# A change to a kernel

A Trainium2 kernel in raw Bass. Each change is traced through the code before it is run; then its result is given, and at the end why.

## The inputs

From the reference program:

~~~python
D_MODEL = 1024
BATCH = 1
SEQ = 512
DEPTH = 1
HEAD_DIM = 64
NSA_HEADS = 8
NSA_KV_HEADS = 2
NSA_REP = NSA_HEADS // NSA_KV_HEADS
CMP_LEN = 32
CMP_STRIDE = 16
CMP_HIDDEN = 256
SLC_LEN = 64
SLC_COUNT = 16
WINDOW = 512
DSA_HEADS = 8
KV_LATENT = 128
IDX_HEADS = 8
IDX_DIM = 64
IDX_TOPK_MAX = 256
N_HEADS_TOTAL = NSA_HEADS + DSA_HEADS
MIX_WIDTH = N_HEADS_TOTAL * HEAD_DIM
N_BUCKETS = 32
BUCKET_EXACT = 16
BUCKET_MAX_DIST = 128
N_EXPERTS = 32
TOP_K = 4
D_EXPERT = D_MODEL
SWIGLU_LIMIT = 7.0
SWIGLU_ALPHA = 1.702
MOE_BLOCK = 128
Q_BLOCK = 128
SLC_Q_BLOCK = 32
FORCE_SCORE = 1e4
LN_EPS = 1e-5
RMS_EPS = 1e-6
DEEPNORM_ALPHA = (2 * DEPTH) ** 0.25
DEEPNORM_BETA = (8 * DEPTH) ** -0.25
IN_COLS = sum(IN_SPLITS)
kernel_name = 'hybrid_nsa_dsa_moe_deepnorm_block'
~~~

The reference program's inputs, by name, type and shape:

~~~text
x: float32 [1, 512, 1024]
c: float32 [1, 1024]
w_ada: float32 [1, 1024, 6144]
b_ada: float32 [1, 6144]
w_in: float32 [1, 1024, 2528]
cmp_k_pos: float32 [1, 32, 64]
cmp_k_w1: float32 [1, 2048, 256]
cmp_k_w2: float32 [1, 256, 64]
cmp_v_pos: float32 [1, 32, 64]
cmp_v_w1: float32 [1, 2048, 256]
cmp_v_w2: float32 [1, 256, 64]
ckv_gain: float32 [1, 128]
kidx_gain: float32 [1, 64]
kidx_bias: float32 [1, 64]
w_uk: float32 [1, 8, 128, 64]
w_uv: float32 [1, 8, 128, 64]
nsa_out_gain: float32 [1, 512]
dsa_out_gain: float32 [1, 512]
rel_bias: float32 [32, 16]
w_out: float32 [1, 1024, 1024]
ln1_gain: float32 [1, 1024]
ln1_bias: float32 [1, 1024]
w_router: float32 [1, 1024, 32]
b_router: float32 [1, 32]
w_gate: float32 [1, 32, 1024, 1024]
b_gate: float32 [1, 32, 1024]
w_up: float32 [1, 32, 1024, 1024]
b_up: float32 [1, 32, 1024]
w_down: float32 [1, 32, 1024, 1024]
b_down: float32 [1, 32, 1024]
ln2_gain: float32 [1, 1024]
ln2_bias: float32 [1, 1024]
~~~

## The kernel

This version passes the check below. Parts that the changes do not touch are left out, as marked.

~~~python
import math
from contextlib import ExitStack
import concourse.bass as bass
import numpy as np
from concourse import mybir
T = 512
D = 1024
P = 128
QT = T // P
KC = D // P
DH = 64
NH = 8
NG = 2
CMP_LEN, CMP_STRIDE = 32, 16
NCMP = (T - CMP_LEN) // CMP_STRIDE + 1
LC = CMP_LEN * DH // P
FH = 256
TOPK_KEYS = min(256, T // 4)
NE = 32
TOPK_EXP = 4
BIG = 1e30
ALPHA = 2 ** 0.25
N_BUCKETS = 32
EW = 1024
MW = 896
IN_COLS = 2528
W_IN_MOVES = [(896, 2048, 128), (1152, 2176, 152), (1816, 2328, 128), (2456, 2456, 72), (1944, 1536, 512)]
# ... lines 28 to 30 left out
QN, KCC, VCC, KSC, KWC, QD, QI, NAT = 0, 512, 640, 768, 896, 1024, 1536, 2048
NATW = 480
N_VS, N_VW, N_GATE, N_CKV, N_KI, N_WI = 0, 128, 256, 280, 408, 472
SLC, WIN, DSA = 0, 1, 2
STEPS = [(b, p, q) for p in range(4) for q in range(QT) for b in (SLC, WIN)]
STEPS += [(DSA, p, q) for p in range(4, NH) for q in range(QT)]
NS = len(STEPS)
CP = 32
NKK = 56
GT = 32
NX = 128
NXL = NX + 4
NOWHERE = 4096
C_ID, C_TRI, C_IOTA, C_CMASK, C_CAUS, C_TV, C_W = 0, 128, 256, 384, 512, 640, 644
M_J, M_IOTA, M_TIE, M_THR, M_K, M_PAR, M_E, M_W = 0, 1, 33, 66, 82, 210, 338, 339
FIRST_A, FIRST_B = 0, 1
RATE, LEAD, AFTER = 0.72, -0.5, 0.5
CHOSEN_FIRST, CHOSEN = 4, 20
STEP, NONE_LEFT, OUT, LEFT = 256.0, 128.0, -6000.0, 8192.0
def build_layer(nc, a, out):
    f32, bf16, i32, u32 = mybir.dt.float32, mybir.dt.bfloat16, mybir.dt.int32, mybir.dt.uint32
    ALU, ACT, AX = mybir.AluOpType, mybir.ActivationFunctionType, mybir.AxisListType
    ds = bass.ds
    ctx = ExitStack()
    with ctx:
        def sb(name, shape, dt=f32):
            return ctx.enter_context(nc.sbuf_tensor(name, shape, dt))
        def sem(name):
            return ctx.enter_context(nc.semaphore(name))
# ... lines 60 to 68 left out
        def part(first, *shape):
            n = 1
            for s in shape:
                n *= s
            v = att[:, first:first + n]
            if len(shape) == 2:
                v = v.rearrange("p (a b) -> p a b", a=shape[0])
            return v
        qnT = part(0, 4, T)
        kcT, vcT, ksT, kwT = (part(2048 + 512 * n, T) for n in range(4))
# ... lines 79 to 92 left out
        X = pa[:, 2048:4096].rearrange("p (s g t) -> p s g t", s=2, g=NG)
        PT = ringf[:, 16384:19456].rearrange("p (u h n) -> p u h n", u=3, h=2)
# ... lines 95 to 132 left out
        sel_s = ringf[:, 21504:23040].rearrange("p (q t) -> p q t", q=3)
        E_sb = ringf[0:16, 21504:21504 + EW]
        selm = ringf[:, 23040:23808].bitcast(bf16).rearrange("p (q t) -> p q t", q=3)
        ada_bias = ringf[:, 20480:21504].rearrange("p (u n) -> p u n", u=4)
        rst, msq, rtmp = small[:, 580:584], small[:, 584:588], small[:, 588:592]
        ones = ringf[:, 24096:24224]
        cone = ringf[:, 24320:24576].bitcast(bf16)
        banks = ctx.enter_context(nc.psum_tensor("banks", [P, 8, 512], f32))
        bank = [banks[:, n, :] for n in range(8)]
        YB = [(bank[m], bank[n]) for m, n in ((7, 0), (1, 2), (3, 4), (1, 2))]
        XB = [(bank[m], bank[n]) for m, n in ((4, 5), (6, 7), (2, 3), (4, 5))]
        e_d = nc.dram_tensor("bias_by_distance", (16, EW), f32).ap()
        w_out = ringf[:, 8192:16384].rearrange("p (k n) -> p k n", k=KC)
        ada_ring = [ringf[:, n * 4096:(n + 1) * 4096].rearrange("p (k n) -> p k n", k=KC) for n in range(4)]
        ada_half = ada_ring + ada_ring
        rows = [att[:, n * D:(n + 1) * D] for n in (0, 1, 2, 3, 6)]
        g1r, sc2r, sh2r, ln1g, ln1b = rows[0:5]
        ln2g, ln2b = arena[:, 24, :], arena[:, 25, :]
        x1 = xn
        yt = ringf[:, 16384:18432].rearrange("p (u n) -> p u n", u=2)
        h2 = ringf[:, 18432:20480].rearrange("p (u n) -> p u n", u=2)
        h2T = [v.rearrange("p (k t) -> p k t", k=KC) for v in (ringf[:, 20480:21504], hTf[:, 0:1024], hTf[:, 1024:2048], ringf[:, 20480:21504])]
        ada_part = ringf[:, 22016:22784].rearrange("p (u n) -> p u n", u=3)
        w_rt = ringf[:, 23808:24064].rearrange("p (k e) -> p k e", k=KC)
        b_rt = ringf[:, 24064:24096]
        ms = master[:, :, :].rearrange("p a b -> p (a b)")
        cb = cbias[:, :, :].rearrange("p a b -> p (a b)")
        TG = cb[:, 0:198].bitcast(bf16).rearrange("p (q e n) -> p q e n", q=QT, n=3)
        posr = cb[:, 200:332].rearrange("p (q n) -> p q n", q=QT)
        moe_cst = cb[:, 332:365]
        iota4 = moe_cst[:, M_IOTA:M_IOTA + GT].unsqueeze(1).to_broadcast([P, 4, GT])
        TGk = cb[:, 365:377].bitcast(bf16).rearrange("p (q n) -> p q n", q=QT)
        ends_i = cb[:, 445:448].bitcast(i32)
        slot_tok, backv, warm = cb[:, 409:410], cb[:, 410:411], cb[:, 411:412]
        land_i, item_i = ([ms[:, 400 * v + c:400 * v + c + w].bitcast(i32) for v in range(2)] for c, w in ((0, NX + 2), (136, NXL)))
        perm_i, done_i, done7_i, base_i = ([ms[:, 400 * v + c:400 * v + c + NE].bitcast(i32) for v in range(2)] for c in (272, 304, 336, 368))
        G2 = cst[:, 256:512]
        lnst = misc[:, 768:816].rearrange("p (q n) -> p q n", q=QT)
        lnmv = misc[:, 816:824].rearrange("p (q n) -> p q n", q=QT)
        lnr = misc[:, 824:832].rearrange("p (n q) -> p n q", q=QT)
        val = misc[:, 832:840].rearrange("p (n v) -> p n v", v=2)
        held = misc[:, 840:846].rearrange("p (n v) -> p n v", v=2)
        idx_g, idx_s = misc[:, 846:847].bitcast(u32), misc[:, 847:848].bitcast(u32)
        lg, sel, eq4, cum4, ex4 = (ringf[:, 21504 + 128 * n:21632 + 128 * n].rearrange("p (q e) -> p q e", q=QT) for n in range(5))
        fresh = ringf[:, 23568:23696].rearrange("p (q e) -> p q e", q=QT)
        selb = ringf[:, 22144:22208].bitcast(bf16).rearrange("p (q e) -> p q e", q=QT)
        m8 = ringf[:, 22208:22240].rearrange("p (q n) -> p q n", q=QT)
        rsm = ringf[:, 22240:22272].rearrange("p (n q) -> p n q", q=QT)
        tc = ringf[0:NE, 22272:22272 + M_W - M_TIE]
        tie, thr = tc[:, 0:33], tc[:, M_THR - M_TIE:M_THR - M_TIE + 16]
        kth, parity = tc[:, M_K - M_TIE:M_K - M_TIE + NX], tc[:, M_PAR - M_TIE:M_PAR - M_TIE + NX]
        ecol = tc[:, M_E - M_TIE:M_E - M_TIE + 1]
        steps = ringf[0:NE, 22592:23120].rearrange("p (e k) -> p e k", k=16)
        n33, key = ringf[0:NE, 23120:23153], ringf[0:NE, 23160:23193]
        tA, tB, tC = (ringf[0:NE, 23200 + 32 * n:23232 + 32 * n] for n in range(3))
        ccol = [ringf[0:NE, 23296 + n:23297 + n] for n in range(24)]
        other_row, curve = (ringf[0:NE, 22592 + 64 * n:22624 + 64 * n] for n in range(2))
        gap_row, chosen_row, square_row, rises = (cst[0:NE, 512 + NE * n:544 + NE * n] for n in range(4))
        nearest, taken = misc[0:NE, 800:801], misc[0:NE, 801:802]
        second2, rest2, size2, place2, before2, start2, ending2, order2, start1, moved = (misc[0:NE, 802 + n:803 + n] for n in range(10))
        kth7, parity7 = (banks[0:NE, 7, 128 * n:128 * n + 128] for n in range(2))
        place7, part7, ident7 = (banks[0:NE, 7, 256 + NE * n:288 + NE * n] for n in range(3))
        size_row = cb[0:NE, 413:445]
        starts2 = misc[0:NE, 768:800]
        items2 = identb[0:NE, :]
        loads2, diag2 = (cb[0:NE, 377 + 16 * n:393 + 16 * n].bitcast(bf16) for n in range(2))
        cols2, one2 = cb[0:NE, 198:200].bitcast(bf16), cb[0:NE, 412:413].bitcast(bf16)
        trib = identb
        gcl = cst[:, 0:256]
        sig, ucl = (bank[n][:, 0:256] for n in (5, 6))
        yb, xg = (misc[:, 256 * n:256 * n + 256] for n in range(2))
        hTe = misc[:, 512:768].rearrange("p (k t) -> p k t", k=KC)
        brow = ms[:, 0:1536].rearrange("p (b n) -> p b n", b=2)
        actT = ms[:, 1536:1792].rearrange("p (q c t) -> p q c t", q=4, c=2)
        OH = ms[:, 1792:2048].bitcast(bf16).rearrange("p (q n) -> p q n", q=QT)
        def GU(b, k, m):
            return arena[:, 24 * b + 2 * k + m, :]
        def DN(b, q, c):
            return arena[:, 24 * b + 16 + 2 * q + c, :]
        acc = ringf[:, 0:4096].rearrange("p (q n) -> p q n", q=QT)
        ft = ringf[:, 4096:8192].rearrange("p (q n) -> p q n", q=QT)
        ada_d = nc.dram_tensor("conditioning", (3, D), f32).ap()
        h2_d = nc.dram_tensor("moe_input", (4 * T, D // 4), f32).ap()
        acc_d = nc.dram_tensor("moe_output", (4 * T, D // 4), f32).ap()
        h2_rows = h2_d.rearrange("(t j) n -> t (j n)", j=4)
        acc_rows = acc_d.rearrange("(t j) n -> t (j n)", j=4)
        bias_d = nc.dram_tensor("expert_bias", (4 * NE, 768), f32).ap()
        bias_rows_d = bias_d.rearrange("(e j) n -> e j n", j=4)
        loads = {}
        def loaded(name):
            if name not in loads:
                loads[name] = sem("ld_" + name)
            return loads[name]
        chain_s = {k: sem("own_" + k) for k in ("dve", "act", "pool")}
        s_bias = sem("bias_table_ready")
# ... lines 228 to 300 left out
        NPJ = len(proj)
        def w_in_part(col):
            return 0 if col >= NAT else 1 if col >= QI else 4 if col >= QD else 2 if col >= KCC else 3
        def last_step(p):
            return 8 * p + 7 if p < 4 else 4 * p + 19
        def bias_rows(p):
            return (p, p + 4) if p < 4 else (2 * p, 2 * p + 1)
        def half_of(h):
            return slice(h * DH, (h + 1) * DH)
        def index_bank(n):
            return 4 if n % 2 == (n >= 8) else 6
        def pj_scale(i):
            return -0.125 if (i >= 12) else None
        def pj_wait(eng, i):
            if i < 8:
                eng.wait_ge(s_pev[i % 2], i // 2 + 1)
            else:
                eng.wait_ge(s_pev[1], i - 3)
# ... lines 319 to 321 left out
        def _(sp):
            def load(name, dst, src):
                sp.dma_start(dst, src).then_inc(loaded(name), 16)
            def row_load(n, src):
                dst = rows[n] if n < 5 else arena[:, 19 + n, :]
                load("rows", dst, src.to_broadcast([P, D]))
            def ada_load(n):
                c0 = (2, 2, 4, 4, 3, 3, 5, 5)[n] * D + (n % 2) * 512
                load(f"ada{n // 2}", ada_half[n], a["w_ada"][0, :, c0:c0 + 512].rearrange("(k p) n -> p k n", p=P))
# ... lines 331 to 364 left out
            def masters(p):
                for half in range(2):
                    skewed = bass.AP(tensor=e_d.tensor, offset=bias_rows(p)[half] * EW + MW - T, ap=[[1, P], [1, T]])
                    load(f"master{p % 2}", master[:, 2 * (p % 2) + half, :], skewed)
            def masters_after(p):
                sp.wait_ge(s_ttr, 2 * last_step(p) + 2)
                masters(p + 2)
# ... lines 372 to 390 left out
            for n, c in enumerate((2, 4, 3, 5)):
                for j in range(4):
                    c0 = c * D + 256 * j
                    load("ada_bias", ada_bias[32 * j:32 * j + 32, n, :], a["b_ada"][:, c0:c0 + 256].to_broadcast([32, 256]))
            sp.wait_ge(s_sel, 3)
            load("w_rt", w_rt, a["w_router"][0].rearrange("(k p) n -> p k n", p=P))
# ... lines 397 to 406 left out
            def row_of(first, n):
                return first + n if type(first) is int else ds(first + n, 1)
            def gate_up_load(k, e, first, m):
                dst = arena[:, row_of(first, 2 * k + m), :]
                if type(first) is not int:
                    dst = dst.rearrange("p a n -> p (a n)")
                src = a["w_up" if m else "w_gate"][0, e].rearrange("a (p k) n -> k p (a n)", k=KC)[k]
                sp.dma_start(dst, src).then_inc(s_wg[k], 16)
            def down_load(q, e, first, ready=None):
                rows2 = slice(first + 16 + 2 * q, first + 18 + 2 * q) if type(first) is int else ds(first + (16 + 2 * q), 2)
                src = a["w_down"][0, e].rearrange("a (p q c) n -> q p (a c) n", q=4, c=2)[q]
                sp.dma_start(arena[:, rows2, :], src).then_inc(s_wd[q] if ready is None else ready, 16)
            def bias_load(sem_, c0, c1, e, b):
                dst = brow[1:P:GT, b, c0:c1]
                if type(b) is not int:
                    dst = dst.rearrange("p a n -> p (a n)")
                sp.dma_start(dst, bias_rows_d[e, :, c0:c1].rearrange("a j n -> (a j) n")).then_inc(sem_, 16)
# ... lines 424 to 450 left out
            def second(k):
                if k < 4:
                    sp.wait_ge(s_wg[k], 32)
                for m in range(2):
                    gate_up_load(k, eB, 24, m)
            for k in (2, 4, 5, 6, 7):
                second(k)
            def rows_out(q):
                sp.wait_ge(s_h2, q + 1)
                sp.dma_start(h2_rows[q * P:(q + 1) * P, :], h2[:, q % 2, :]).then_inc(s_h2st[q % 2], 16)
                sp.wait_ge(s_x1, q + 1)
                sp.dma_start(acc_rows[q * P:(q + 1) * P, :], x1[:, q, :]).then_inc(s_zst, 16)
# ... lines 463 to 563 left out
            def link(ins):
                own[0] += 1
                ins.then_inc(chain_s["pool"], 1)
                pool.wait_ge(chain_s["pool"], own[0])
# ... lines 568 to 605 left out
            def gather(ready, free):
                pool.wait_ge(s_idx, ready)
                if free is not None:
                    pool.wait_ge(s_xe, free)
                pool.sem_inc(s_past, 1)
                pool.indirect_dma_start(xg, None, h2_d, bass.IndirectOffsetOnAxis(ap=idx_g, axis=0),
                                        bounds_check=4 * T - 1, oob_is_err=False).then_inc(s_g, 16)
            def nowhere(before):
                if before:
                    pool.wait_ge(s_sc, 16 * before)
                pool.indirect_dma_start(acc_d, bass.IndirectOffsetOnAxis(ap=idx_s, axis=0), yb, None,
                                        bounds_check=4 * T - 1, oob_is_err=False, compute_op=ALU.add).then_inc(s_sc, 16)
            def scatter(moved, weighted, landed):
                pool.wait_ge(s_ix, moved)
                pool.wait_ge(s_yb, weighted)
                pool.wait_ge(s_sc, landed)
                pool.sem_inc(s_past, 1)
                pool.indirect_dma_start(acc_d, bass.IndirectOffsetOnAxis(ap=idx_s, axis=0), yb, None,
                                        bounds_check=4 * T - 1, oob_is_err=False, compute_op=ALU.add).then_inc(s_sc, 16)
# ... lines 625 to 657 left out
            def x_transposes(q):
                for k in range(KC):
                    last = nc.tensor.transpose(XB[q][k // 4][:, (k % 4) * P:(k % 4 + 1) * P], xn[:, q, k * P:(k + 1) * P], ident)
                last.then_inc(s_xT, 1)
# ... lines 662 to 675 left out
            def index_pair(n):
                q, hp = n // 4 + 1, n % 4
                for hh in range(2):
                    last = nc.tensor.matmul(bank[index_bank(n) + hh][:, 0:(q + 1) * P], qiT[half_of(hh), hp, q * P:(q + 1) * P],
                                            kiT[half_of(hh), 0:(q + 1) * P], start=True, stop=True)
                last.then_inc(s_is, 1)
# ... lines 682 to 778 left out
            def quarters_part(i, m):
                if m == 0:
                    pe.wait_ge(loaded(f"ada{i}"), 48)
                    pe.wait_ge(s_qev, i + 1)
                for k in (2 * m, 2 * m + 1):
                    for j in range(4):
                        last = nc.tensor.matmul(bank[7][32 * j:32 * j + 32, 0:256], siluc[:, k:k + 1].to_broadcast([P, 32]),
                                                ada_half[2 * i + j // 2][:, k, (j % 2) * 256:(j % 2 + 1) * 256],
                                                start=(k == 0), stop=(k == KC - 1))
                if m == 3:
                    last.then_inc(s_quart, 1)
# ... lines 790 to 803 left out
            def roots_spread(n):
                pe.wait_ge(s_rt, n + 1)
                for q in range(QT):
                    last = nc.tensor.matmul(bank[4 if n else 7][:, q * P:(q + 1) * P], rst[:, q:q + 1].to_broadcast([P, P]), ident,
                                            start=True, stop=True)
                last.then_inc(s_rb, 1)
            def mixed(q, n, k0, k1):
                for k in range(k0, k1):
                    pe.wait_ge(s_mix, k + 1 if k >= 4 else 4)
                    last = nc.tensor.matmul(YB[q][n][:, :], mixT[:, k, q * P:(q + 1) * P], w_out[:, k, n * 512:(n + 1) * 512],
                                            start=(k == 0), stop=(k == KC - 1))
                if k1 == KC:
                    last.then_inc(s_y, 1)
# ... lines 817 to 854 left out
            def transposes(s):
                q = STEPS[s][2]
                pe.wait_ge(s_nrm, 2 * s + 2)
                if s:
                    pe.wait_ge(s_Tev, s)
                for half in range(2):
                    for kb in range(q + 1):
                        last = nc.tensor.transpose(bank[3 + half][:, kb * P:(kb + 1) * P], Sb[:, s % 4, half, kb * P:(kb + 1) * P], ident)
                last.then_inc(s_T, 1)
# ... lines 864 to 909 left out
            def router_transposes(q):
                pe.wait_ge(s_h2, q + 1)
                if q >= 2:
                    pe.wait_ge(s_rTev, 2 * q - 2)
                b = 3 if q % 2 else 5
                for k in range(KC):
                    last = nc.tensor.transpose(bank[b + k // 4][:, (k % 4) * P:(k % 4 + 1) * P], h2[:, q % 2, k * P:(k + 1) * P], ident)
                last.then_inc(s_rT, 1)
            def router_logits(q):
                pe.wait_ge(s_rTev, 2 * q + 2)
                for k in range(KC):
                    last = nc.tensor.matmul(bank[7 if q < 3 else 0][:, q * NE:(q + 1) * NE], h2T[q][:, k, :], w_rt[:, k, :], start=(k == 0), stop=(k == KC - 1))
                last.then_inc(s_rl, 1)
# ... lines 923 to 953 left out
            def slots():
                for q in range(QT):
                    last = nc.tensor.matmul(bank[4][:, 0:6], OH[:, q, :], TGk[:, q, :], start=(q == 0), stop=(q == QT - 1))
                last.then_inc(s_rtm, 1)
# ... lines 958 to 965 left out
            def strip(j):
                return slice(GT * j, GT * j + GT)
            def quarter(j):
                return slice(256 * j, 256 * j + 256)
            def two(v):
                return v.rearrange("p (m n) -> p m n", m=2)
            def gate_up(b, k, landed):
                pe.wait_ge(s_wg[k], landed)
                for j in range(4):
                    last = nc.tensor.matmul(two(bank[2 * b][strip(j), :]), hTe[:, k, :],
                                            arena[:, 24 * b + 2 * k:24 * b + 2 * k + 2, quarter(j)],
                                            start=False, stop=(k == KC - 1), skip_group_check=True)
                last.then_inc(s_a if k == KC - 1 else s_gu, 1)
            def down(b, q, landed):
                pe.wait_ge(s_wd[q], landed)
                for c in range(2):
                    for j in range(4):
                        last = nc.tensor.matmul(bank[2 * b + 1][strip(j), 0:256], actT[:, q, c, :], DN(b, q, c)[:, quarter(j)],
                                                start=False, stop=(q == 3 and c == 1), skip_group_check=True)
                last.then_inc(s_c if q == 3 else s_dn, 1)
            def down_begins(b, landed, ready):
                pe.wait_ge(s_at, ready)
                pe.wait_ge(s_db, ready)
                for q in (0, 1):
                    down(b, q, landed)
# ... lines 991 to 1000 left out
            def land(m, v):
                return pe.value_load(land_i[v][0:1, ds(m, 1)], min_val=0, max_val=NE - 1)
            def table_products(v):
                pe.wait_ge(s_rows2, v + 1)
                nc.tensor.matmul(bank[4][:, 32:64], one2[:, 0:1].to_broadcast([NE, P]), diag2, start=True, stop=True)
                nc.tensor.matmul(bank[4][0:1, 64:192], cols2[:, 0:1], items2, start=True, stop=True)
                nc.tensor.matmul(bank[4][0:1, 192:320], cols2[:, 1:2], items2, start=True, stop=True)
                nc.tensor.matmul(bank[4][0:1, 320:352], cols2[:, 0:1], loads2, start=True, stop=True)
                nc.tensor.matmul(bank[4][0:1, 352:384], cols2[:, 2:3], loads2, start=True, stop=True)
                nc.tensor.matmul(bank[4][0:1, 384:416], cols2[:, 3:4], loads2, start=True, stop=True).then_inc(s_pos2, 1)
            def next_slots(m):
                pe.wait_ge(s_oh, m + 3)
                pe.wait_ge(s_idx, m + 2)
                slots()
            def gate_up_begins(b, m, at):
                pe.wait_ge(s_gb, m + 1)
                pe.wait_ge(s_xe, m + 1)
                for k in range(6):
                    gate_up(b, k, at * 32 + 32)
            def second_half(b, m, at, at1):
                down_begins(1 - b, at1 * 16 + 16, m)
                for k in (6, 7):
                    gate_up(b, k, at * 32 + 32)
            def rest_of_down(b, at):
                for q in (2, 3):
                    down(b, q, at * 16 + 16)
# ... lines 1027 to 1041 left out
            def two_items(i, v):
                next_slots(i * 2 - 1)
                rest_of_down(0, land(i * 2 - 2, v))
                at = land(i * 2, v)
                gate_up_begins(0, i * 2, at)
                at1 = land(i * 2 - 1, v)
                second_half(0, i * 2, at, at1)
                next_slots(i * 2)
                rest_of_down(1, at1)
                after = land(i * 2 + 1, v)
                gate_up_begins(1, i * 2 + 1, after)
                second_half(1, i * 2 + 1, after, at)
# ... lines 1054 to 1069 left out
        def _(act):
# ... lines 1071 to 1080 left out
            def projected(i):
                act.wait_ge(s_proj, i + 1)
                dst = proj[i][2]
                src = bank[i % 4][:, 0:dst.shape[-1]]
                sc = pj_scale(i)
                nc.scalar.activation(dst, src, ACT.Copy, scale=1.0 if sc is None else sc).then_inc(s_pev[1], 1)
            def relu_pair(n):
                w = (n // 4 + 2) * P
                act.wait_ge(s_is, n + 1)
                if n >= 2:
                    act.wait_ge(s_isc, 2 * n - 2)
                nc.scalar.activation(rel[:, n % 2, :, 0:w], banks[:, index_bank(n):index_bank(n) + 2, 0:w], ACT.Relu).then_inc(s_relu, 1)
            def after_projection(i):
                if i == 3:
# ... lines 1095 to 1132 left out
            def pair_out(p):
                if p < 4:
                    act.wait_ge(s_O, p + 1)
                else:
                    act.wait_ge(s_PV, last_step(p) + 1)
                nc.scalar.activation(mixT[:, p, :], bank[5 + p % 2][:, :], ACT.Copy).then_inc(s_oev, 1)
            def beside(s):
                if s in (2, 4):
                    g = (s - 2) // 2
                    act.wait_ge(s_cSub, g + 1)
                    nc.scalar.activation(Pc[g], Pc[g], ACT.Exp, scale=-1.0).then_inc(s_cExp, 1)
                if s in (7, 9):
                    g = (s - 7) // 2
                    act.wait_ge(s_cT, g + 1)
                    nc.scalar.activation(PcT[g], bank[7 - g][:, :], ACT.Copy).then_inc(s_cTev, 1)
                for p in range(NH - 1):
                    if s == last_step(p) + 4:
                        pair_out(p)
            for s in range(NS + 2):
# ... lines 1152 to 1158 left out
                if s >= 2:
                    n = (STEPS[s - 2][2] + 1) * P
                    act.wait_ge(s_T, s - 1)
                    if s >= 5:
                        act.wait_ge(s_PV, s - 4)
                    nc.scalar.activation(PT[:, (s - 2) % 3, :, 0:n], banks[:, 3:5, 0:n], ACT.Copy).then_inc(s_Tev, 1)
            pair_out(NH - 1)
            def h2T_evac(q):
                act.wait_ge(s_rT, q + 1)
                if q == 3:
                    act.wait_ge(s_rl, 1)
                b = 3 if q % 2 else 5
                for n in range(2):
                    nc.scalar.activation(h2T[q][:, 4 * n:4 * n + 4, :], bank[b + n][:, :].rearrange("p (k t) -> p k t", k=4), ACT.Copy).then_inc(s_rTev, 1)
# ... lines 1173 to 1183 left out
            def sigmoid(read, free):
                act.wait_ge(s_gdr, read)
                act.wait_ge(s_pr, free)
                nc.scalar.activation(sig, gcl, ACT.Sigmoid, scale=1.702).then_inc(s_sig, 1)
            def next_sigmoid(m):
                act.wait_ge(s_sig, m)
                nc.scalar.activation(warm, moe_cst[:, M_J:M_J + 1], ACT.Sigmoid)
                sigmoid(m + 1, m + 1)
# ... lines 1192 to 1201 left out
            def link(ins):
                own[0] += 1
                ins.then_inc(chain_s["act"], 1)
                act.wait_ge(chain_s["act"], own[0])
            def root(q, scale):
                nc.scalar.activation(lnr[:, 0, q:q + 1], lnr[:, 0, q:q + 1], ACT.Sqrt, scale=scale).then_inc(s_lr, 1)
# ... lines 1208 to 1218 left out
        def _(dve):
            own = [0]
            def link(ins):
                own[0] += 1
                ins.then_inc(chain_s["dve"], 1)
                dve.wait_ge(chain_s["dve"], own[0])
# ... lines 1225 to 1234 left out
            nc.vector.tensor_copy(cbias[:, 25:41, :], bank[7][:, 0:128].rearrange("p (n h) -> p n h", h=NH))
            nc.vector.tensor_copy(cbias[:, 41:NKK, :], bank[7][:, 128:136].unsqueeze(1).to_broadcast([P, NKK - 41, NH])).then_inc(s_cbsb, 1)
            dve.wait_ge(s_ada, 1)
            dve.wait_ge(loaded("bada"), 32)
            cols = bank[7][:, :].rearrange("p (j c r) -> p c j r", j=4, c=4)[:, :, :, 0]
            def four(v):
                return v.rearrange("p (c j) -> p c j", c=2)
# ... lines 1242 to 1300 left out
            def gelu_argument():
                dve.wait_ge(s_hid, 1)
                link(nc.vector.tensor_copy(gelu, bank[4][:, 0:FH]))
                link(nc.vector.tensor_tensor(gt1, gelu, gelu, ALU.mult))
                link(nc.vector.tensor_scalar(gt1, gt1, 0.044715, 1.0, ALU.mult, ALU.add))
                nc.vector.tensor_tensor(gt1, gt1, gelu, ALU.mult).then_inc(s_ga, 1)
            def gelu_product():
                dve.wait_ge(s_gt, 1)
                link(nc.vector.tensor_scalar(gt1, gt1, 0.5, 0.5, ALU.mult, ALU.add))
                nc.vector.tensor_tensor(gelu, gelu, gt1, ALU.mult).then_inc(s_gel, 1)
            def topk_round(n):
# ... lines 1312 to 1318 left out
                gt, eq = score[:, 0:w], work[:, 0:w]
                nc.vector.tensor_scalar(eq, sc, max8[:, 7:8], None, ALU.is_equal)
                link(nc.vector.tensor_scalar(gt, sc, max8[:, 7:8], 0.0, ALU.is_gt, ALU.add, accum_out=cnt))
                nc.vector.tensor_scalar(need, cnt, -1.0, float(TOPK_KEYS), ALU.mult, ALU.add)
# ... lines 1323 to 1361 left out
            def quads(v):
                return v.rearrange("p (q j c) -> p q j c", q=QT, j=4)
            def cmp_shift(g):
                dve.wait_ge(s_cS, 1)
                cb = bass.AP(tensor=cbias[:, :, :].tensor, offset=31 * NH + 4 * g,
                             ap=[list(cbias[:, :, :].ap[0]), [8 * NH, QT], [1, 4], [-NH, CP]])
                link(nc.vector.tensor_tensor(quads(Pc[g]), quads(bank[7 - g][:, :]), cb, ALU.add))
                link(nc.vector.tensor_reduce(cm[:, 0, :, :], quads(Pc[g]), AX.X, ALU.min))
                nc.vector.tensor_tensor(quads(Pc[g]), quads(Pc[g]), cm[:, 0, :, :].unsqueeze(3).to_broadcast([P, QT, 4, CP]),
                                        ALU.subtract).then_inc(s_cSub, 1)
            def cmp_sum(g):
                dve.wait_ge(s_cExp, g + 1)
                cmask = cst[:, C_CMASK:C_CMASK + QT * CP].rearrange("p (q c) -> p q c", q=QT).unsqueeze(2).to_broadcast([P, QT, 4, CP])
                link(nc.vector.tensor_tensor(quads(Pc[g]), quads(Pc[g]), cmask, ALU.mult))
                link(nc.vector.tensor_reduce(cm[:, 1, :, :], quads(Pc[g]), AX.X, ALU.add))
            def cmp_weight(g):
                link(nc.vector.scalar_tensor_tensor(cm[:, 2, :, :], cm[:, 1, :, :], 0.0, cm[:, 1, :, :], ALU.is_equal, ALU.add))
                link(nc.vector.reciprocal(cm[:, 3, :, :], cm[:, 2, :, :]))
                gates = gsig[:, :, 12 * g:12 * g + 12].rearrange("p q (j b) -> p q j b", b=3)[:, :, :, 0]
                link(nc.vector.tensor_tensor(cm[:, 3, :, :], cm[:, 3, :, :], gates, ALU.mult))
                nc.vector.tensor_tensor(quads(Pc[g]), quads(Pc[g]), cm[:, 3, :, :].unsqueeze(3).to_broadcast([P, QT, 4, CP]),
                                        ALU.mult).then_inc(s_cN, 1)
            def quarters_used(n):
                dve.wait_ge(loaded("ada_bias"), 256)
                dve.wait_ge(s_quart, n + 2)
                nc.vector.scalar_tensor_tensor(ada_part[:, n, :] if n < 3 else G2, bank[7][:, 0:256], 0.0 if n == 2 else 1.0,
                                               ada_bias[:, n, :], ALU.add, ALU.add).then_inc(s_qev, 1)
            def mean_squares(n):
                dve.wait_ge(s_ss, n + 1)
                link(nc.vector.tensor_scalar(msq, bank[3 if n else 7][:, 0:QT], 1.0 / 512, 1e-6, ALU.mult, ALU.add))
                link(nc.vector.tensor_scalar(rst.bitcast(i32), msq.bitcast(i32), -0.5, float(0x5f3759df), ALU.mult, ALU.add))
            def newton(last):
                link(nc.vector.tensor_tensor(rtmp, rst, rst, ALU.mult))
                link(nc.vector.scalar_tensor_tensor(rtmp, rtmp, -0.5, msq, ALU.mult, ALU.mult))
                ins = nc.vector.scalar_tensor_tensor(rst, rtmp, 1.5, rst, ALU.add, ALU.mult)
                if last:
                    ins.then_inc(s_rt, 1)
                else:
                    link(ins)
            def scaled(n, first, end):
                dve.wait_ge(s_rb, n + 1)
                for k in range(4 * n + first, 4 * n + end):
                    nc.vector.scalar_tensor_tensor(mixT[:, k, :], mixT[:, k, :], og[:, k:k + 1], bank[4 if n else 7][:, :],
                                                   ALU.mult, ALU.mult).then_inc(s_mix, 1)
# ... lines 1406 to 1437 left out
            def statistics(src, q):
                for half in range(2):
                    last = nc.vector.bn_stats(lnst[:, q, half * 6:(half + 1) * 6], src[:, half * 512:(half + 1) * 512])
                link(last)
                link(nc.vector.bn_aggr(lnmv[:, q, :], lnst[:, q, :].rearrange("p (a b) -> p a b", a=2)))
                return nc.vector.tensor_scalar(lnr[:, 0, q:q + 1], lnmv[:, q, 1:2], 1e-5, None, ALU.add)
            def choices():
                dve.wait_ge(s_rl, 3)
                qs, n = slice(0, 3), 3
                lgs, chosen, equal, cum = lg[:, qs, :], sel[:, qs, :], eq4[:, qs, :], cum4[:, qs, :]
                link(nc.vector.tensor_tensor(lgs, bank[7][:, 0:n * NE].rearrange("p (q e) -> p q e", q=n), b_rt.unsqueeze(1).to_broadcast([P, n, NE]), ALU.add))
                for q in range(n):
                    last = nc.vector.max(m8[:, q, :], lg[:, q, :])
                link(last)
                fourth = m8[:, qs, 3:4].to_broadcast([P, n, NE])
                nc.vector.tensor_tensor(ex4[:, qs, :], lgs, m8[:, qs, 0:1].to_broadcast([P, n, NE]), ALU.subtract).then_inc(s_rnm, 1)
                nc.vector.tensor_tensor(equal, lgs, fourth, ALU.is_equal)
                link(nc.vector.tensor_tensor(chosen, lgs, fourth, ALU.is_gt))
                link(nc.vector.tensor_reduce(rsm[:, 1, qs], chosen, AX.X, ALU.add))
                link(nc.vector.tensor_tensor_scan(cum4[:, qs, :].rearrange("p q e -> p (q e)"), fresh[:, qs, :].rearrange("p q e -> p (q e)"),
                                                  equal.rearrange("p q e -> p (q e)"), 0.0, ALU.mult, ALU.add))
                link(nc.vector.tensor_tensor(cum, cum, rsm[:, 1, qs].unsqueeze(2).to_broadcast([P, n, NE]), ALU.add))
                link(nc.vector.scalar_tensor_tensor(cum, cum, float(TOPK_EXP), equal, ALU.is_le, ALU.mult))
                link(nc.vector.tensor_tensor(chosen, chosen, cum, ALU.add))
                nc.vector.tensor_copy(selb[:, qs, :], chosen).then_inc(s_selb, 1)
            def choice(q):
                dve.wait_ge(s_rl, q + 1)
                link(nc.vector.tensor_tensor(lg[:, q, :], bank[0][:, q * NE:(q + 1) * NE], b_rt, ALU.add))
                link(nc.vector.max(m8[:, q, :], lg[:, q, :]))
                nc.vector.tensor_scalar(rsm[:, 0, q:q + 1], m8[:, q, 0:1], -1.0, None, ALU.mult).then_inc(s_rnm, 1)
                nc.vector.tensor_scalar(eq4[:, q, :], lg[:, q, :], m8[:, q, 3:4], None, ALU.is_equal)
                link(nc.vector.tensor_scalar(sel[:, q, :], lg[:, q, :], m8[:, q, 3:4], 0.0, ALU.is_gt, ALU.add, accum_out=rsm[:, 1, q:q + 1]))
                nc.vector.tensor_scalar(rsm[:, 2, q:q + 1], rsm[:, 1, q:q + 1], -1.0, float(TOPK_EXP), ALU.mult, ALU.add)
                link(nc.vector.tensor_tensor_scan(cum4[:, q, :], cone[:, 0:NE], eq4[:, q, :], 0.0, ALU.mult, ALU.add))
                link(nc.vector.scalar_tensor_tensor(cum4[:, q, :], cum4[:, q, :], rsm[:, 2, q:q + 1], eq4[:, q, :], ALU.is_le, ALU.mult))
                link(nc.vector.tensor_tensor(sel[:, q, :], sel[:, q, :], cum4[:, q, :], ALU.add))
                nc.vector.tensor_copy(selb[:, q, :], sel[:, q, :]).then_inc(s_selb, 1)
            dve.wait_ge(loaded("x"), 32)
            dve.wait_ge(loaded("rows"), 80)
            for q in range(QT):
                if q == 3:
                    nc.vector.memset(TG, 0.0)
                    nc.vector.memset(posr, -1e4)
                    nc.vector.memset(TGk, -float(NOWHERE))
                    nc.vector.memset(val, 0.0)
                    link(nc.vector.memset(backv, 0.0))
                    for q2 in range(QT):
                        nc.vector.tensor_copy(TGk[:, q2, 0:1], cst[:, C_TV:C_TV + 1])
# ... lines 1486 to 1488 left out
                    dve.wait_ge(s_x1, q - 1)
                    dve.wait_ge(s_h2, q - 1)
                for half in range(2):
                    hs = slice(half * 512, (half + 1) * 512)
                    dve.wait_ge(s_y, 2 * q + half + 1)
                    last = nc.vector.tensor_tensor(t[:, hs], YB[q][half][:, :], g1r[:, hs], ALU.mult)
                last.then_inc(s_yrd, 1)
                dve.wait_ge(s_yrd, q + 1)
                link(nc.vector.scalar_tensor_tensor(t, x1[:, q, :], ALPHA, t, ALU.mult, ALU.add))
                statistics(t, q).then_inc(s_lv, 1)
                dve.wait_ge(s_lr, q + 1)
                link(nc.vector.reciprocal(lnr[:, 1, q:q + 1], lnr[:, 0, q:q + 1]))
                nc.vector.tensor_scalar(t, t, lnmv[:, q, 0:1], lnr[:, 1, q:q + 1], ALU.subtract, ALU.mult).then_inc(s_xh, 1)
                dve.wait_ge(s_xh, q + 1)
                if q == 0:
                    dve.wait_ge(s_ab, 1)
                if q >= 2:
                    dve.wait_ge(s_h2st[q % 2], 16)
                    dve.wait_ge(s_rT, q - 1)
                link(nc.vector.tensor_tensor(h2[:, q % 2, :], t, sc2r, ALU.mult))
                nc.vector.tensor_tensor(h2[:, q % 2, :], h2[:, q % 2, :], sh2r, ALU.add).then_inc(s_h2, 1)
            dve.wait_ge(loaded("w_rt"), 32)
            def rows_transposed(landed):
                dve.wait_ge(s_g, landed)
                nc.vector.transpose(hTe, xg.rearrange("p (t k) -> p k t", k=KC)).then_inc(s_xe, 1)
            def activations_transposed(ready, free):
                dve.wait_ge(s_act, ready)
                dve.wait_ge(s_c, free)
                nc.vector.transpose(actT, gcl.rearrange("p (t q c) -> p q c t", q=4, c=2)).then_inc(s_at, 1)
            def one_hot_rows(e):
                for q in range(QT):
                    last = nc.vector.tensor_scalar(OH[:, q, :].rearrange("p (j t) -> p j t", j=4), iota4, posr[:, q, e], backv, ALU.subtract, ALU.is_equal)
                return last
            def one_hot_weights(e):
                nc.vector.tensor_scalar(backv, backv, -0.5 * GT, None, ALU.add)
                nc.vector.tensor_copy(TGk[:, :, 3:6], TG[:, :, e, :].rearrange("p q a n -> p q (a n)")).then_inc(s_oh, 1)
            def one_hot(e):
                one_hot_rows(e)
                one_hot_weights(e)
            def moved_on(summed, before, after, weighted):
                dve.wait_ge(s_idx, summed)
                dve.wait_ge(s_ws, before)
                nc.vector.tensor_copy(held, val[:, 0:3, :]).then_inc(s_val, 1)
                dve.wait_ge(s_val, after)
                dve.wait_ge(s_yb, weighted)
                nc.vector.tensor_copy(val[:, 1:4, :], held).then_inc(s_ws, 1)
            def slot_values(done, after):
                dve.wait_ge(s_rtm, done)
                nc.vector.tensor_reduce(val[:, 0, 1:2], bank[4][:, 3:6], AX.X, ALU.add)
                nc.vector.tensor_reduce(slot_tok, bank[4][:, 0:3], AX.X, ALU.add).then_inc(s_val, 1)
                dve.wait_ge(s_val, after)
                nc.vector.tensor_scalar(idx_g, slot_tok, 4.0, moe_cst[:, M_J:M_J + 1], ALU.mult, ALU.add)
                nc.vector.tensor_scalar(val[:, 0, 0:1], slot_tok, 4.0, moe_cst[:, M_J:M_J + 1], ALU.mult, ALU.add).then_inc(s_idx, 1)
            def scatter_indices(moved, landed):
                dve.wait_ge(s_ws, moved)
                dve.wait_ge(s_sc, landed)
                nc.vector.tensor_copy(idx_s, val[:, 3, 0:1]).then_inc(s_ix, 1)
            def weighted(b, moved, free):
                dve.wait_ge(s_ws, moved)
                dve.wait_ge(s_sc, free)
                nc.vector.scalar_tensor_tensor(yb, bank[2 * b + 1][:, 0:256], val[:, 3, 1:2], G2, ALU.mult, ALU.mult).then_inc(s_yb, 1)
            def gate_up_bias(b, landed, read):
                dve.wait_ge(s_bg, landed)
                dve.wait_ge(s_urd, read)
                dve.sem_inc(s_dpast, 1)
                nc.vector.stream_shuffle(bank[2 * b][:, :], brow[:, b, 0:512], [1] * GT).then_inc(s_gb, 1)
            def down_bias(b, landed, read):
                dve.wait_ge(s_bd, landed)
                dve.wait_ge(s_yb, read)
                dve.sem_inc(s_dpast, 1)
                nc.vector.stream_shuffle(bank[2 * b + 1][:, 0:256], brow[:, b, 512:768], [1] * GT).then_inc(s_db, 1)
            def load_of(m, v):
                return dve.value_load(land_i[v][0:1, ds(m, 1)], min_val=0, max_val=NE - 1) * 16 + 16
            def expert_of(m, v):
                return ds(dve.value_load(item_i[v][0:1, ds(m, 1)], min_val=0, max_val=NE), 1)
            choices()
            choice(3)
            dve.wait_ge(loaded("cst"), 48)
            nc.vector.tensor_copy(idx_s, moe_cst[:, M_J:M_J + 1])
            dve.sem_inc(s_ws, 1)
            dve.sem_inc(s_pr, 1)
            dve.sem_inc(s_act, 1)
            dve.sem_inc(s_c, 1)
            dve.sem_inc(s_yb, 2)
            nc.vector.tensor_copy(kth7, kth)
            nc.vector.tensor_copy(parity7, parity)
            nc.vector.tensor_copy(ident7, ident[0:NE, 0:NE])
            nc.vector.memset(one2, 1.0)
            link(nc.vector.tensor_tensor(key, tie, tie, ALU.mult))
            nc.vector.tensor_scalar(key, key, 1e6, 1.0, ALU.is_gt, ALU.add)
            dve.wait_ge(s_pos, 1)
            link(nc.vector.scalar_tensor_tensor(cum4, bank[5][:, 0:128].rearrange("p (q e) -> p q e", q=QT), 1e4, sel, ALU.add, ALU.mult))
            link(nc.vector.tensor_scalar(cum4, cum4, -1e4, None, ALU.add))
            nc.vector.tensor_copy(posr[:, :, FIRST_A], cum4[:, :, FIRST_A])
            link(nc.vector.tensor_scalar(posr[:, :, FIRST_B], cum4[:, :, FIRST_B], 0.5 * GT, None, ALU.add))
            first = slice(FIRST_A, FIRST_A + 1)
            one_hot_rows(first).then_inc(s_selb, 1)
            dve.wait_ge(s_pos, 2)
            link(nc.vector.tensor_reduce(slot_tok, bank[4][:, 0:3], AX.X, ALU.add))
            nc.vector.tensor_scalar(idx_g, slot_tok, 4.0, moe_cst[:, M_J:M_J + 1], ALU.mult, ALU.add)
            nc.vector.tensor_scalar(val[:, 0, 0:1], slot_tok, 4.0, moe_cst[:, M_J:M_J + 1], ALU.mult, ALU.add).then_inc(s_idx, 1)
            dve.wait_ge(s_rex, 2)
            link(nc.vector.tensor_tensor(ex4, ex4, sel, ALU.mult))
            link(nc.vector.tensor_reduce(rsm[:, 3, :], ex4, AX.X, ALU.add))
            link(nc.vector.reciprocal(rsm[:, 4, :], rsm[:, 3, :]))
            link(nc.vector.tensor_tensor(ex4, ex4, rsm[:, 4, :].unsqueeze(2).to_broadcast([P, QT, NE]), ALU.mult))
            for n in range(3):
                link(nc.vector.tensor_copy(TG[:, :, 0:NE, n], ex4))
                if n < 2:
                    link(nc.vector.tensor_tensor(ex4, ex4, TG[:, :, 0:NE, n], ALU.subtract))
            one_hot_weights(first)
            dve.wait_ge(s_qev, 5)
            dve.wait_ge(s_open, 1)
            gate_up_bias(0, 16, 0)
            dve.wait_ge(s_rtm, 1)
            nc.vector.tensor_reduce(val[:, 0, 1:2], bank[4][:, 3:6], AX.X, ALU.add).then_inc(s_val, 1)
            dve.wait_ge(s_val, 1)
            one_hot(slice(FIRST_B, FIRST_B + 1))
# ... lines 1607 to 1610 left out
            def total_where(mask, dst):
                link(nc.vector.tensor_tensor_reduce(out=tC, in0=mask, in1=n_row, scale=1.0, scalar=0.0,
                                                    op0=ALU.mult, op1=ALU.add, accum_out=dst))
            def row_of(col, dst):
                link(nc.vector.transpose(dst, col.to_broadcast([NE, NE])))
            def values_in_turn(m):
                moved_on(m + 2, m + 2, m * 2 + 4, m + 1)
                slot_values(m + 3, m * 2 + 5)
# ... lines 1619 to 1635 left out
            def body_back(m, landed, v=1):
                if type(m) is int and m == 2:
                    tables_kept(0)
                    one_hot(expert_of(4, v))
                    values_in_turn(m)
                if type(m) is int and m == 9:
                    tables_kept(1)
                if type(m) is int and m == 0:
                    one_hot(slice(FIRST_B, FIRST_B + 1))
                elif type(m) is not int or m > 1:
                    one_hot(expert_of(m + 3, v))
                scatter_indices(m + 3, landed)
            def switching_curve():
                nc.vector.tensor_scalar(kcol, ecol, NE + 1.0, None, ALU.add)
                link(nc.vector.scalar_tensor_tensor(ends_at, cum, RATE, rank, ALU.mult, ALU.subtract))
                link(nc.vector.scalar_tensor_tensor(ends_at, second, 1e3, ends_at, ALU.mult, ALU.add))
                link(nc.vector.tensor_scalar(ends_at, ends_at, LEAD - RATE / 2 - AFTER, None, ALU.add))
                row_of(ends_at, curve)
                link(nc.vector.tensor_scalar(tC, curve, kcol, 0.0, ALU.is_lt, ALU.add, accum_out=passed))
                link(nc.vector.tensor_scalar(passed, passed, kcol, 1.0 / RATE, ALU.add, ALU.mult))
                link(nc.vector.tensor_scalar(passed, passed, 12288.0 - LEAD / RATE, -12288.0, ALU.add, ALU.add))
                row_of(passed, curve)
                nc.vector.tensor_tensor(rises[:, 0:NE - 1], curve[:, 1:NE], curve[:, 0:NE - 1], ALU.subtract)
            def gaps_begun():
                nc.vector.tensor_scalar(other_row, tA, 128.0 - (NE - 1) + 0.5, OUT, ALU.is_le, ALU.mult)
                link(nc.vector.scalar_tensor_tensor(gap_row, tie[:, 0:NE], 1.0 / 1024, n_row, ALU.mult, ALU.add))
                link(nc.vector.tensor_tensor(gap_row, gap_row, other_row, ALU.add))
                link(nc.vector.tensor_scalar(gap_row, gap_row, n_row[:, FIRST_B:FIRST_B + 1], curve[:, 0:1], ALU.add, ALU.subtract))
            def choose(k):
                link(nc.vector.tensor_tensor_reduce(out=square_row, in0=gap_row, in1=gap_row, scale=-1.0, scalar=-NONE_LEFT * NONE_LEFT,
                                                    op0=ALU.mult, op1=ALU.max, accum_out=nearest))
                link(nc.vector.tensor_scalar(chosen_row, square_row, nearest, None, ALU.is_equal))
                link(nc.vector.tensor_tensor_reduce(out=part7, in0=chosen_row, in1=size_row, scale=1.0, scalar=0.0,
                                                    op0=ALU.mult, op1=ALU.add, accum_out=taken))
                link(nc.vector.scalar_tensor_tensor(gap_row, chosen_row, STEP * (k + 1), gap_row, ALU.mult, ALU.add))
                link(nc.vector.tensor_scalar(gap_row, gap_row, taken, rises[:, k:k + 1], ALU.add, ALU.subtract))
            def order_so_far():
                link(nc.vector.tensor_tensor(part7, gap_row, gap_row, ALU.mult))
                link(nc.vector.tensor_scalar(part7, part7, NONE_LEFT * NONE_LEFT, None, ALU.is_lt))
                link(nc.vector.scalar_tensor_tensor(square_row, part7, LEFT, gap_row, ALU.mult, ALU.add))
                link(nc.vector.tensor_tensor(square_row, square_row, place7, ALU.max))
                link(nc.vector.tensor_tensor_reduce(out=part7, in0=square_row, in1=ident7, scale=1.0, scalar=0.0,
                                                    op0=ALU.mult, op1=ALU.add, accum_out=place2))
            def table_rows():
# ... lines 1680 to 1683 left out
                link(nc.vector.scalar_tensor_tensor(start2, before2, 2.0, rest2, ALU.mult, ALU.add))
                nc.vector.tensor_tensor(moved, start2, start1, ALU.subtract)
                link(nc.vector.transpose(starts2, start2.to_broadcast([NE, NE])))
                link(nc.vector.scalar_tensor_tensor(ending2, size2, 2.0, start2, ALU.mult, ALU.add))
                nc.vector.tensor_scalar(items2, kth7, start2, None, ALU.is_ge)
                link(nc.vector.tensor_scalar(part7, starts2, start2, 0.0, ALU.is_lt, ALU.add, accum_out=order2))
                nc.vector.tensor_scalar(diag2, ident7, moved, None, ALU.mult)
                nc.vector.tensor_scalar(loads2, kth7[:, 0:NE], order2, None, ALU.is_equal)
                link(nc.vector.scalar_tensor_tensor(items2, kth7, ending2, items2, ALU.is_lt, ALU.mult))
                nc.vector.tensor_copy(cols2[:, 1:2], order2)
                nc.vector.tensor_scalar(cols2[:, 2:3], start2, -1.0, None, ALU.add)
                nc.vector.tensor_copy(start1, start2)
                nc.vector.scalar_tensor_tensor(items2, parity7, second2, items2, ALU.is_equal, ALU.mult).then_inc(s_rows2, 1)
            def tables_kept(v):
                dve.wait_ge(s_pos2, v + 1)
# ... lines 1699 to 1707 left out
                nc.vector.tensor_copy(base_i[v][0:1, :], streams)
                nc.vector.scalar_tensor_tensor(posr[:, :, 0:NE], starts.unsqueeze(1).to_broadcast([P, QT, NE]), 16.0, posr[:, :, 0:NE],
                                               ALU.mult, ALU.add).then_inc(s_tables, 1)
                dve.wait_ge(s_tables, v + 1)
            link(nc.vector.tensor_tensor(steps, bank[6][0:NE, 0:NE + 1].unsqueeze(2).to_broadcast([NE, NE + 1, 16]),
                                         thr.unsqueeze(1).to_broadcast([NE, NE + 1, 16]), ALU.is_gt))
            link(nc.vector.tensor_reduce(n33, steps, AX.X, ALU.add))
            link(nc.vector.tensor_tensor(n33, n33, key, ALU.max))
# ... lines 1716 to 1725 left out
            total_where(tA, sumA)
            link(nc.vector.scalar_tensor_tensor(gap, total, 0.5, sumA, ALU.mult, ALU.subtract))
            link(nc.vector.tensor_scalar(fill, rank, gap, float(NE - 1), ALU.add, ALU.is_ge))
            link(nc.vector.scalar_tensor_tensor(fill, rank, NE - 1.5, fill, ALU.is_lt, ALU.mult))
# ... lines 1730 to 1739 left out
            nc.vector.tensor_copy(cols2[:, 3:4], second)
            nc.vector.tensor_scalar(start1, ecol, float(FIRST_B - NE), None, ALU.is_equal)
            link(nc.vector.tensor_scalar(tB, tA, NE - 0.5, None, ALU.is_lt))
            total_where(tB, nA)
# ... lines 1744 to 1750 left out
            gaps_begun()
            nc.vector.tensor_copy(posr[:, :, FIRST_B + 1:NE], cum4[:, :, FIRST_B + 1:NE]).then_inc(s_below, 1)
            body_front(0, 0, 32, 32, 16)
            body_back(0, 32)
# ... lines 1755 to 1767 left out
            def item(b, m, v):
                body_front(b, m, m * 16 + 32, m * 16 + 16, load_of(m, v))
                body_back(m, m * 16 + 16, v)
                weighted(1 - b, m + 3, m * 16 + 16)
                gate_up_bias(b, load_of(m + 2, v), m + 1)
# ... lines 1773 to 1829 left out
def kernel(**inputs):
# ... lines 1831 to 1834 left out
    for name, value in list(inputs.items()) + list(constants().items()):
        value = np.ascontiguousarray(value)
        arrays[f"in_{name}"] = value
        aps[name] = nc.dram_tensor(f"in_{name}", value.shape, mybir.dt.from_np(value.dtype), kind="ExternalInput").ap()
    out = nc.dram_tensor("out", (1, T, D), mybir.dt.float32, kind="ExternalOutput").ap()
# ... lines 1840 to 1843 left out
~~~

## The check

Each version is built for the chip and then run in the instruction-level simulator with its race detector on. The run must end, and the outputs must be finite and agree with the reference within bounds. A version can fail by a data race, a semaphore race, a deadlock, NaN or inf, wrong values, a read of memory that it has not written, or a refusal by the build. The simulator fills memory that was never written with NaN and refuses most reads of bytes that still belong to an earlier tile.

## Change 1, to the kernel above

~~~diff
--- before.py
+++ after.py
@@ -160,7 +160,7 @@
         TG = cb[:, 0:198].bitcast(bf16).rearrange("p (q e n) -> p q e n", q=QT, n=3)
         posr = cb[:, 200:332].rearrange("p (q n) -> p q n", q=QT)
         moe_cst = cb[:, 332:365]
-        iota4 = moe_cst[:, M_IOTA:M_IOTA + GT].unsqueeze(1).to_broadcast([P, 4, GT])
+        iota16 = moe_cst[:, M_IOTA:M_IOTA + GT].unsqueeze(1).unsqueeze(1).to_broadcast([P, QT, 4, GT])
         TGk = cb[:, 365:377].bitcast(bf16).rearrange("p (q n) -> p q n", q=QT)
         ends_i = cb[:, 445:448].bitcast(i32)
         slot_tok, backv, warm = cb[:, 409:410], cb[:, 410:411], cb[:, 411:412]
@@ -1516,11 +1516,10 @@
                 dve.wait_ge(s_c, free)
                 nc.vector.transpose(actT, gcl.rearrange("p (t q c) -> p q c t", q=4, c=2)).then_inc(s_at, 1)
             def one_hot_rows(e):
-                for q in range(QT):
-                    last = nc.vector.tensor_scalar(OH[:, q, :].rearrange("p (j t) -> p j t", j=4), iota4, posr[:, q, e], backv, ALU.subtract, ALU.is_equal)
-                return last
+                slab = posr[:, :, e].unsqueeze(3).to_broadcast([P, QT, 4, GT])
+                return nc.vector.scalar_tensor_tensor(OH.rearrange("p q (j t) -> p q j t", j=4), iota16, backv, slab, ALU.add, ALU.is_equal)
             def one_hot_weights(e):
-                nc.vector.tensor_scalar(backv, backv, -0.5 * GT, None, ALU.add)
+                nc.vector.tensor_scalar(backv, backv, 0.5 * GT, None, ALU.add)
                 nc.vector.tensor_copy(TGk[:, :, 3:6], TG[:, :, e, :].rearrange("p q a n -> p q (a n)")).then_inc(s_oh, 1)
             def one_hot(e):
                 one_hot_rows(e)
~~~

### Trace

1. Hunk by hunk.
 - Hunk 1 replaces the view `iota4` ([P, 4, GT]) by `iota16` ([P, QT, 4, GT]) over the same 32 columns of `moe_cst`.
 - Hunk 2a replaces four `tensor_scalar` calls by one `scalar_tensor_tensor`, writing all of `OH` (512 bf16 per partition) and reading `iota16`, `backv` and a broadcast `slab` of `posr`.
 - Hunk 2b flips the step of `backv` from -16 to +16. No semaphore, bank or allocation changes.

2. Does the comparison keep its meaning? Before, `subtract` then `is_equal` gave `iota - posr == backv`, so a slot matched at iota = posr + backv. Now `(iota + backv) == posr` matches at iota = posr - backv. With the step negated, every trip has the negative of its former `backv`, so the two agree.

3. By hand.
 - First trip: `memset(backv, 0.0)`, so iota == posr[FIRST_A] on both sides.
 - Second trip: `posr[:, :, FIRST_B]` holds cum4 + 16. Formerly iota = cum4 + 16 - 16; now backv = +16 and iota + 16 == cum4 + 16, the same slot.
 - Middle trip, the tenth: backv is 144 instead of -144, and the match is at posr - 144 both ways.
 - Last trip: the magnitude is 16 times the preceding trips, at most some hundreds, and the integers are exact in fp32. An unchosen token starts from -1e4 and stays far from iota + backv.

4. Does another reader of `backv` rely on the old sign? The printed uses are the view, the memset, `one_hot_rows` and `one_hot_weights`. `tables_kept` updates `posr` by `starts` times 16, with no `backv` in its printed lines. `body_front` is partly left out, so a reader there cannot be excluded; none is printed.

5. Shapes. `moe_cst[:, 1:33]` is [P, 32]; two `unsqueeze(1)` give [P, 1, 1, 32], broadcast to [P, 4, 4, 32]. `posr` is [P, 4, 33]; with `e` a one-wide slice it is [P, 4, 1], and `unsqueeze(3)` gives [P, 4, 1, 1], broadcast to the same shape. `OH` is [P, 4, 128], seen as [P, 4, 4, 32]. All three hold 512 elements, in order q, j, t. Broadcasting an existing one-wide axis already occurs in `col.to_broadcast([NE, NE])`.

6. Is a dynamic `e` legal there? `expert_of` returns `ds(register, 1)`, which keeps the axis, and `TG[:, :, e, :]` already feeds a tensor operand that way. The register changes only the start offset; the broadcast axes carry step 0.

7. Does the instruction take three free dimensions? `cmp_shift` passes [P, QT, 4, CP] on all operands, but to `tensor_tensor`; the printed `scalar_tensor_tensor` calls reach two free dimensions, as in `posr[:, :, 0:NE]`. The Trainium skill does not say what this layout allows. Here `OH` is contiguous, `iota16` reduces to steps [0 by 16, 1 by 32], and `slab` to [33 by 4, 0 by 128], so each pattern fits two dimensions if adjacent ones are merged. Whether merging occurs or is needed remains unresolved, the main build risk.

8. Operand legality otherwise: all tensors are SBUF views starting at partition 0, so the different-quadrant hang on the skill's VectorE page does not apply. `backv` is a [P, 1] fp32 pointer scalar, and a bf16 SBUF output is ordinary. The operation order `(in0 add scalar) is_equal in1` follows the signature used in `cum <= 4, times equal`.

9. Ordering. Is `posr` settled before the read? The first build follows `link(... posr[:, :, FIRST_B] ...)`, whose own-semaphore wait closes the chain; in-order VectorE completion covers the unlinked FIRST_A copy just before it. After the tables, `dve.wait_ge(s_tables, v + 1)` guards the rewritten `posr`.

10. `backv` is rewritten directly after the read in `one_hot_rows`. This is a write after a read on one engine, and the former fourth call stood in the same place. The next read of `backv` comes past waits such as `s_val` on later VectorE increments.

11. Signals: `one_hot_rows(first).then_inc(s_selb, 1)` still increments once, now on the sole writer. For `s_oh`, the TGk copy follows `OH` on VectorE and PE waits `s_oh` at `m + 3` before `slots()`. The removed calls carried no waits. Reuse of `OH` against PE stays behind the surrounding waits, some in the unseen part of `body_front`.

12. Weighing. The arithmetic is an exact restatement, and the signals are intact. The riskiest new access is the register-offset, doubly broadcast `slab` in a three-dimensional `scalar_tensor_tensor`; its equal element counts and its reduction to two dimensions speak for acceptance. A pass is forecast, with a build refusal as the main alternative.

Verdict before the run: it passes the check (chance of passing: 73 in 100).

### Result

The version was refused by the build.

~~~text
AssertionError: scalar_tensor_tensor: in0 lowers to [[448, 128], [0, 4], [0, 4], [1, 32]], which has 3 free dimensions of more than one element; the compiler back end takes at most two besides the partition dimension (contiguous dimensions merge: slice or rearrange the operand so that they do, or issue one scalar_tensor_tensor per outer index) (the compiler back end: "ScalarTensorTensor instruction requires 2D or 3D inputs")
  line 1839, in kernel: build_layer(nc, aps, out)
  line 1218, in build_layer: @block.vector
  line 1584, in _: one_hot_rows(first).then_inc(s_selb, 1)
  line 1520, in one_hot_rows: return nc.vector.scalar_tensor_tensor(OH.rearrange("p q (j t) -> p q j t", j=4), iota16, backv, slab, ALU.add, ALU.is_equal)
~~~

## Why change 1 failed

Another version passed the same check. Against the failing version:

~~~diff
--- before.py
+++ after.py
@@ -160,7 +160,7 @@
         TG = cb[:, 0:198].bitcast(bf16).rearrange("p (q e n) -> p q e n", q=QT, n=3)
         posr = cb[:, 200:332].rearrange("p (q n) -> p q n", q=QT)
         moe_cst = cb[:, 332:365]
-        iota16 = moe_cst[:, M_IOTA:M_IOTA + GT].unsqueeze(1).unsqueeze(1).to_broadcast([P, QT, 4, GT])
+        iota4 = moe_cst[:, M_IOTA:M_IOTA + GT].unsqueeze(1).to_broadcast([P, 4, GT])
         TGk = cb[:, 365:377].bitcast(bf16).rearrange("p (q n) -> p q n", q=QT)
         ends_i = cb[:, 445:448].bitcast(i32)
         slot_tok, backv, warm = cb[:, 409:410], cb[:, 410:411], cb[:, 411:412]
@@ -191,6 +191,7 @@
         nearest, taken = misc[0:NE, 800:801], misc[0:NE, 801:802]
         second2, rest2, size2, place2, before2, start2, ending2, order2, start1, moved = (misc[0:NE, 802 + n:803 + n] for n in range(10))
         kth7, parity7 = (banks[0:NE, 7, 128 * n:128 * n + 128] for n in range(2))
+        iota7 = banks[:, 7, 352:480]
         place7, part7, ident7 = (banks[0:NE, 7, 256 + NE * n:288 + NE * n] for n in range(3))
         size_row = cb[0:NE, 413:445]
         starts2 = misc[0:NE, 768:800]
@@ -1516,8 +1517,8 @@
                 dve.wait_ge(s_c, free)
                 nc.vector.transpose(actT, gcl.rearrange("p (t q c) -> p q c t", q=4, c=2)).then_inc(s_at, 1)
             def one_hot_rows(e):
-                slab = posr[:, :, e].unsqueeze(3).to_broadcast([P, QT, 4, GT])
-                return nc.vector.scalar_tensor_tensor(OH.rearrange("p q (j t) -> p q j t", j=4), iota16, backv, slab, ALU.add, ALU.is_equal)
+                return nc.vector.scalar_tensor_tensor(OH, iota7.unsqueeze(1).to_broadcast([P, QT, P]), backv,
+                                                      posr[:, :, e].to_broadcast([P, QT, P]), ALU.add, ALU.is_equal)
             def one_hot_weights(e):
                 nc.vector.tensor_scalar(backv, backv, 0.5 * GT, None, ALU.add)
                 nc.vector.tensor_copy(TGk[:, :, 3:6], TG[:, :, e, :].rearrange("p q a n -> p q (a n)")).then_inc(s_oh, 1)
@@ -1572,6 +1573,7 @@
             nc.vector.tensor_copy(kth7, kth)
             nc.vector.tensor_copy(parity7, parity)
             nc.vector.tensor_copy(ident7, ident[0:NE, 0:NE])
+            nc.vector.tensor_copy(iota7.rearrange("p (j t) -> p j t", j=4), iota4)
             nc.vector.memset(one2, 1.0)
             link(nc.vector.tensor_tensor(key, tie, tie, ALU.mult))
             nc.vector.tensor_scalar(key, key, 1e6, 1.0, ALU.is_gt, ALU.add)
~~~

The refusal comes from `one_hot_rows`, at the call `nc.vector.scalar_tensor_tensor(OH.rearrange("p q (j t) -> p q j t", j=4), iota16, backv, slab, ALU.add, ALU.is_equal)`. The rule is in the message: this instruction takes at most two free dimensions of more than one element besides the partition dimension, after contiguous dimensions merge.

`iota16` broadcasts 32 columns over QT and over 4, and it lowers to `[[448, 128], [0, 4], [0, 4], [1, 32]]`. The message counts three free dimensions, so the two step-0 dimensions are counted separately. The 32-element run cannot join the dimension outside it either, because that one has step 0 and not 32. The old code stayed within two, since each `tensor_scalar` handled one `q` with `iota4` as [P, 4, GT].

The passing version writes the 4 by 32 repetition out once, with `nc.vector.tensor_copy(iota7.rearrange("p (j t) -> p j t", j=4), iota4)`, into 128 contiguous PSUM columns. The operand is then `iota7.unsqueeze(1).to_broadcast([P, QT, P])`: one step-0 dimension of 4 and a run of 128. `posr[:, :, e].to_broadcast([P, QT, P])` and `OH` also have two free dimensions. The operand is really reduced, so this cures the fault and does not silence a check.

On a chip. The build refuses this version, so no program exists and nothing reaches a chip.

The trace in hindsight. Step 7 found the right place and asked the right question, but left it "unresolved" and then leaned on a helpful merge: "`iota16` reduces to steps [0 by 16, 1 by 32]". The message shows that the two zero-step dimensions stayed apart. Step 12 turned that assumed reduction into a reason for acceptance. It also named the register-offset `slab` as the riskiest access, while the message names in0, `iota16`, at the call `one_hot_rows(first)`, whose index is static.

Step 7's own comparison pointed the other way. `cmp_shift` gives `tensor_tensor` the shape [P, QT, 4, CP], while the printed `scalar_tensor_tensor` calls stop at two free dimensions, and the removed loop over `q` kept every operand within two. That contrast could have set the forecast towards a refusal; the exact limit is in the message.

Step 3's last-trip line, "16 times the preceding trips, at most some hundreds", gives no count of the trips and is too low: 512 tokens with 4 experts each, in items of `GT = 32`, need at least 64 trips, so the magnitude passes 1000. That is still exact in fp32, and nothing in the result turns on it. The sign algebra of step 2 agrees with the passing version, which keeps both `0.5 * GT` and `ALU.add`.

To carry over. When per-index `tensor_scalar` calls are folded into one `scalar_tensor_tensor`, count each operand's free dimensions as they lower: more than two is refused, and two broadcast dimensions around a contiguous run came out as three here.
